# A change to a kernel

A Trainium2 kernel in Tile. Each change is traced through the code before it is run; then its result is given, and at the end why.

## The inputs

From the reference program:

~~~python
D_MODEL = 1024
BATCH = 1
SEQ = 1024
DEPTH = 1
PLE_DIM = 256
W_CONV = D_MODEL
CONV_GROUPS = 8
CONV_K = 31
HG_HEAD_DIM = 128
W_HGRN = D_MODEL
HG_HEADS = W_HGRN // HG_HEAD_DIM
W_MIX = W_CONV + W_HGRN
CHUNK = 64
EPS = 1e-6
W_IN_COLS = 3 * W_CONV + 4 * W_HGRN
_first_inputs = first_inputs
_narrow_inputs = first_inputs
Q_BLOCK = 128
MAX_STREAM_OFFSET = 4096
D_RNN = D_MODEL
LRU_BLOCK_W = 256
LRU_BLOCKS = D_RNN // LRU_BLOCK_W
CONV_W = 4
LRU_C = 8.0
MLA_HEADS = 16
V_HEAD = D_MODEL // MLA_HEADS
QK_NOPE = 64
QK_ROPE = 32
QK_HEAD = QK_NOPE + QK_ROPE
Q_LORA = 768
KV_LORA = 256
ROPE_THETA = 10000.0
N_BRANCH = 2
IN_SPLITS = (D_RNN, D_RNN, Q_LORA, KV_LORA, QK_ROPE, N_BRANCH * D_MODEL)
D_IN = sum(IN_SPLITS)
N_GROUPS = 4
EXPERTS_PER_GROUP = 8
N_EXPERTS = N_GROUPS * EXPERTS_PER_GROUP
TOP_K = 2
D_EXPERT = 256
MOE_BLOCK = 128
_drawn_inputs = setup_inputs
def setup_inputs(seed=0):
    out = dict(first_inputs(seed))
    for name, value in second_inputs(seed + 1).items():
        if name != "x":
            out[name + "_2"] = value
    return out
def setup_inputs(seed=0):
    import zlib
    import numpy as np
    out = dict(_drawn_inputs(seed))
    spreads = {}
    factors = {'norm_mix_g_2': 8.0,
     'w_in_2': 2.791,
     'conv_w_2': 22.648,
     'conv_b_2': 64.0,
     'lru_wa_2': 64.0,
     'lru_ba_2': 64.0,
     'lru_wx_2': 64.0,
     'lru_bx_2': 64.0,
     'lru_lambda_2': 64.0,
     'q_a_g_2': 8.0,
     'w_uq_2': 8.0,
     'kv_a_g_2': 8.0,
     'w_ukv_2': 8.0,
     'q_norm_g_2': 8.0,
     'k_norm_g_2': 8.0,
     'w_out_2': 2.752,
     'norm_ffn_g_2': 8.0,
     'router_group_w_2': 6.4,
     'router_group_b_2': 64.0,
     'router_expert_w_2': 6.262,
     'router_expert_b_2': 55.729,
     'w_gate_2': 5.892,
     'w_up_2': 5.533,
     'w_down_2': 5.532}
    for name, (base, spread) in spreads.items():
        noise = np.random.default_rng([zlib.crc32(name.encode()), seed]).standard_normal(out[name].shape)
        drawn = base * np.exp(spread * noise) if base else spread * noise
        out[name] = __import__('jax').numpy.asarray(drawn.astype(out[name].dtype))
    for name, factor in factors.items():
        out[name] = (out[name] * factor).astype(out[name].dtype)
    return out
~~~

## The kernel

This version passes the check below. Parts that the changes do not touch are left out, as marked.

~~~python
import math
from contextlib import ExitStack
import concourse.bass as bass
import concourse.tile as tile
from concourse import mybir
F32 = mybir.dt.float32
F32R = mybir.dt.float32r
BF = mybir.dt.bfloat16
I32 = mybir.dt.int32
AF = mybir.ActivationFunctionType
OP = mybir.AluOpType
AX = mybir.AxisListType
PSUM = bass.MemoryType.PSUM
DRAM = bass.MemoryType.DRAM
T = 1024
D = 1024
EPS = 1e-6
NT = T // 128
KD = D // 128
TAPS = 31
PAD = TAPS - 1
VECS = [("ln_g", 8), ("conv_w", 8 * TAPS), ("conv_b", 8), ("cn_g", 8), ("cn_b", 8), ("b_pw2", 8), ("lb", 16),
        ("on_g", 8), ("pe_g", 8), ("mix_g", 8), ("cw2", 32), ("cb2", 8), ("ba", 8), ("bx", 8), ("lam", 8),
        ("qa_g", 6), ("kva_g", 2), ("qn_g", 1), ("kn_g", 1), ("ffn_g", 8)]
VOFF = {}
# ... lines 26 to 29 left out
NV = _o
def b32(x):
    return x.bitcast(F32)
class Ctx:
    pass
def setup(tc, ctx, ins):
# ... lines 36 to 38 left out
    pool = lambda name, bufs=1, **k: ctx.enter_context(tc.tile_pool(name=name, bufs=bufs, **k))
# ... lines 40 to 45 left out
    g.ident = c.tile([128, 128], F32, name="ident")
    one = c.tile([128, 128], F32, name="one")
# ... lines 48 to 52 left out
    g.vec = c.tile([128, NV], F32, name="vec")
    nc.sync.dma_start(g.vec, ins["vecs"])
    g.mhalf = c.tile([128, 64], F32, name="mhalf")
    nc.vector.memset(g.mhalf, -0.5)
    return g
def V(g, name, i, n=1):
    return g.vec[:, VOFF[name] + i:VOFF[name] + i + n]
def pm(g):
    return g.ps.tile([128, 512], F32, name="pm", tag="pm", bufs=3)
def pa(g):
    return g.ps.tile([128, 2, 512], F32, name="pa", tag="pa", bufs=2)
def pg(g, *shape):
    return g.ps.tile([128, *shape], F32, name="pg", tag="pg", bufs=1)
def rstd(g, out, ss, inv_n, n):
    nc = g.nc
    t = g.wp.tile([128, 64], F32, name="rst", tag="rst", bufs=4)
    nc.gpsimd.tensor_scalar(t[:, :n], ss, inv_n, EPS, op0=OP.mult, op1=OP.add)
    nc.gpsimd.tensor_tensor(out, t[:, :n], g.mhalf[:, :n], op=OP.pow)
def split_psum(g, h, l, src, scale=None):
    nc = g.nc
    if scale is None:
        nc.scalar.activation(h, src, AF.Copy)
        nc.vector.tensor_tensor(l, src, b32(h), op=OP.subtract)
    else:
        nc.scalar.activation(h, src, AF.Copy, scale=scale)
        nc.vector.scalar_tensor_tensor(l, src, scale, b32(h), op0=OP.mult, op1=OP.subtract)
def piece(g, ap, a, b):
    nc = g.nc
    pool, braw, bufs = g.W
    raw = pool.tile([128, a, b], F32, name="wr", tag="wr", bufs=braw)
    h = pool.tile([128, a, b], F32R, name="wh", tag="wh", bufs=bufs)
    l = pool.tile([128, a, b], F32R, name="wl", tag="wl", bufs=bufs)
    nc.sync.dma_start(raw, ap)
    nc.scalar.activation(h, raw, AF.Copy)
    nc.vector.tensor_tensor(l, raw, b32(h), op=OP.subtract)
    return h, l
def mm3(nc, out, lh, ll, rh, rl, first, last):
    nc.tensor.matmul(out, lh, rh, start=first, stop=False)
    nc.tensor.matmul(out, lh, rl, start=False, stop=False)
    nc.tensor.matmul(out, ll, rh, start=False, stop=last)
def flat(ps):
    return ps.rearrange("p a b -> p (a b)")
def bcol(i):
    return slice((i % 4) * 128, (i % 4) * 128 + 128)
def tcol(i):
    return slice(i * 128, i * 128 + 128)
HALF = (slice(0, 512), slice(512, 1024))
def normed(g, x, sq, ss, n, gain=None):
    nc = g.nc
    nc.scalar.activation(sq, x, AF.Square, accum_out=ss[:, 0:1])
    rstd(g, ss[:, 1:2], ss[:, 0:1], 1.0 / D, 1)
    if gain is None:
        nc.vector.tensor_scalar(n, x, ss[:, 1:2], None, op0=OP.mult)
    else:
        nc.vector.scalar_tensor_tensor(n, x, ss[:, 1:2], gain, op0=OP.mult, op1=OP.mult)
def transposed(g, ns, gname, oh, ol):
    nc = g.nc
    for k in range(KD):
        p = pm(g)
        for i in range(4):
            nc.tensor.transpose(p[:, tcol(i)], ns[i][:, tcol(k)], g.ident)
        split_psum(g, oh(k), ol(k), p, V(g, gname, k))
def phase_a(g, u, gp):
    nc, tc, ins = g.nc, g.tc, g.ins
    uh, ul = u
    def z(col, evac):
        wh, wl = piece(g, ins["w_in"][col], KD, 128)
        for s in HALF:
            p = pm(g)
            for k in range(KD):
                mm3(nc, p, wh[:, k], wl[:, k], uh[:, k, s], ul[:, k, s], k == 0, k == KD - 1)
            evac(p, s)
    with ExitStack() as ctx:
        pool = lambda name, bufs=1, **k: ctx.enter_context(tc.tile_pool(name=name, bufs=bufs, **k))
        cp = pool("cp")
        hp = lambda name, bufs=1: cp.tile([128, T], F32, name=name, tag="h" + name, bufs=bufs)
        c3 = lambda a: a.rearrange("p (c t) -> p c t", t=128)
        lb0, lb1 = V(g, "lb", 0, 8), V(g, "lb", 8, 8)
        lt = cp.tile([128, 6, 8], F32, name="lt")
# ... lines 132 to 141 left out
        for m in (1, 2, 4, 8, 16, 32, 64):
            mk = cp.tile([128, 64 // m, m], F32, name=f"mk{m}")
# ... lines 144 to 148 left out
        cen = cp.tile([128, 128], F32, name="cen")
        nc.vector.tensor_scalar(cen, g.ident, -1.0 / 128, None, op0=OP.add)
        TAGS = (("qe", 2), ("ke", 2), ("vv", 2), ("at", 1))
        for grp in range(2):
            ns = []
            for i in range(4):
# ... lines 155 to 158 left out
                ss = cp.tile([128, 2], F32, name="ss", tag="nss", bufs=4)
# ... lines 160 to 164 left out
        def conv_in(i):
            sg = cp.tile([128, T], F32, name="sg", tag="sg", bufs=1)
            z(C_GLU[i], lambda p, s: nc.scalar.activation(sg[:, s], p, AF.Sigmoid))
            v = vs[i] = cp.tile([128, PAD + T], F32, name="v", tag="v", bufs=2)
            nc.gpsimd.memset(v[:, :PAD], 0.0)
            z(C_VAL[i], lambda p, s: nc.vector.tensor_tensor(v[:, PAD + s.start:PAD + s.stop], p, sg[:, s], op=OP.mult))
        def conv(i):
            v = vs.pop(i)
            acc = cp.tile([128, T], F32, name="acc", tag="acc", bufs=1)
# ... lines 174 to 181 left out
            y = cp.tile([128, T], F32, name="y", tag="y", bufs=1)
            nc.scalar.activation(y, pc, AF.Copy)
            sq = cp.tile([128, T], F32, name="sqc", tag="sqc", bufs=1)
# ... lines 185 to 188 left out
            rv = cp.tile([128, 16], F32, name="rv", tag="rv", bufs=2)
# ... lines 190 to 196 left out
            sg = cp.tile([128, T], F32, name="sgc", tag="sqc", bufs=1)
# ... lines 198 to 200 left out
        def head_in(i):
            f, ke, q, qe = hp("f", 2), hp("ke", 2), hp("q"), hp("qe", 2)
            def ev_f(p, s):
                nc.scalar.activation(f[:, s], p, AF.Sigmoid)
                nc.scalar.activation(ke[:, s], p, AF.Sigmoid, scale=-1.0)
# ... lines 206 to 208 left out
            def ev_q(p, s):
                nc.scalar.activation(q[:, s], p, AF.Sigmoid)
                nc.vector.tensor_tensor(q[:, s], p, q[:, s], op=OP.mult)
# ... lines 212 to 217 left out
            dg = cp.tile([128, 8], F32, name="dg", tag="dg", bufs=2)
            nc.vector.tensor_copy(dg, pd)
            vT, v = hp("vT"), hp("vv", 2)
            def ev_i(p, s):
                nc.scalar.activation(vT[:, s], p, AF.Copy)
                pt = pm(g)
                for c in range(s.start // 128, s.stop // 128):
                    nc.tensor.transpose(pt[:, bcol(c)], vT[:, tcol(c)], g.ident)
                nc.scalar.activation(v[:, s], pt, AF.Copy)
            z(C_I[i], ev_i)
            heads[i] = f, ke, qe, dg, v
        def head(i):
# ... lines 230 to 234 left out
            for m in (1, 2, 4, 8, 16, 32, 64):
# ... lines 236 to 251 left out
                nx = cp.tile([128, n2], F32, name=f"pr{m}", tag=f"pr{m}", bufs=1)
# ... lines 253 to 274 left out
            ss = cp.tile([128, 16], F32, name="hss", tag="hss", bufs=2)
# ... lines 276 to 280 left out
            def ev_g(p, s):
                nc.scalar.activation(gz[:, s], p, AF.Sigmoid)
                nc.vector.tensor_tensor(gz[:, s], p, gz[:, s], op=OP.mult)
# ... lines 284 to 297 left out
    for i in range(8):
        def ev(p, s):
            gt = gp.tile([128, 512], F32, name="gt", tag="gt", bufs=2)
            nc.scalar.activation(gt, p, AF.Sigmoid)
            nc.vector.tensor_tensor(gt, p, gt, op=OP.mult)
            nc.sync.dma_start(g.gt[i][:, s], gt)
        z(C_GATE[i], ev)
def load_split(g, pool, src, h, l, tag="xe", bufs=4):
    nc = g.nc
    r = pool.tile([128, T], F32, name="lsr", tag=tag, bufs=bufs)
    nc.sync.dma_start(r, src)
    nc.scalar.activation(h, r, AF.Copy)
    nc.vector.tensor_tensor(l, r, b32(h), op=OP.subtract)
def gemm_tm(g, w, act, kk, evac):
    nc = g.nc
    for nh in range(2):
        pcs = [piece(g, w[nh, q], 2, 512) for q in range(kk // 2)]
        for t in range(NT):
            p = pm(g)
            for k in range(kk):
                h, l = pcs[k // 2]
                mm3(nc, p, *act(k, t), h[:, k % 2], l[:, k % 2], k == 0, k == kk - 1)
            evac(t, nh, p)
def tok(ap, tp, nh):
    return ap[tp * 256:tp * 256 + 256, HALF[nh]].rearrange("(b p) n -> p b n", p=128)
def paired(g, pool, src, fn, after=None):
    cur = {}
    def evac(t, nh, p):
        if t % 2 == 0:
            cur[0] = pool.tile([128, 2, 512], F32, name="xe", tag="xe", bufs=4)
            if src is not None:
                g.nc.sync.dma_start(cur[0], tok(src, t // 2, nh))
        fn(cur[0][:, t % 2], t, nh, p)
        if after is not None and t % 2:
            after(cur[0], t // 2, nh)
    return evac
def nt_tile(ntp):
    return [ntp.tile([128, KD, 512], F32R, name=f"nt{s}", tag=f"nt{s}", bufs=2) for s in "hl"]
def phase_a2(g, ap, tp):
    nc, ins = g.nc, g.ins
    parts = []
    for i in range(8):
        h = ap.tile([128, T], F32R, name="ah", tag="ah", bufs=8)
        l = ap.tile([128, T], F32R, name="al", tag="al", bufs=8)
        load_split(g, tp, g.yh[i], h, l)
        parts.append((h, l))
    gemm_tm(g, ins["w_out_b"], lambda k, t: [x[:, tcol(t)] for x in parts[k]], KD,
            paired(g, tp, ins["x"], lambda x, t, nh, p: nc.vector.tensor_tensor(x, p, x, op=OP.add),
                   lambda x, tp_, nh: nc.sync.dma_start(tok(g.hp, tp_, nh), x)))
def conv_parts(g, chp, tp):
    parts = []
    for i in range(8):
        h = chp.tile([128, T], F32R, name="ch", tag="ch", bufs=8)
        l = chp.tile([128, T], F32R, name="cl", tag="cl", bufs=8)
        load_split(g, tp, g.cn[i], h, l)
        parts.append((h, l))
    return parts
def phase_pw2(g, parts, yc, tp):
    nc, ins = g.nc, g.ins
    for c in range(8):
        if c % 4 == 0:
            pcs = [piece(g, ins["w_pw2"][c // 4, q], 2, 512) for q in range(4)]
        gt = tp.tile([128, T], F32, name="gt", tag="xe", bufs=4)
# ... lines 361 to 372 left out
def phase_b(g, yc, ntp):
    nc, tc, ins = g.nc, g.tc, g.ins
    with ExitStack() as ctx:
        pool = lambda name, bufs=1, **k: ctx.enter_context(tc.tile_pool(name=name, bufs=bufs, **k))
        bp = pool("b")
        h = bp.tile([128, NT, D], F32, name="h")
        fg = bp.tile([128, D], F32, name="fg")
# ... lines 380 to 383 left out
        pt = []
        for k in range(2):
            ph = bp.tile([128, T], F32R, name=f"ph{k}")
            pl = bp.tile([128, T], F32R, name=f"pl{k}")
            load_split(g, bp, ins["pT"][k], ph, pl)
            pt.append((ph, pl))
        def norm(grp, gname):
            ns = []
            for i in range(4):
                sq = bp.tile([128, D], F32, name="sq", tag="sq", bufs=1)
                ss = bp.tile([128, 2], F32, name="ss", tag="nss", bufs=8)
                n = bp.tile([128, D], F32, name="n", tag="xe", bufs=4)
                normed(g, h[:, grp * 4 + i], sq, ss, n)
                ns.append(n)
            u = nt_tile(ntp)
            transposed(g, ns, gname, lambda k: u[0][:, k], lambda k: u[1][:, k])
            return u
# ... lines 401 to 405 left out
        def add_gate(x, t, nh, p):
            gt = bp.tile([128, 512], F32, name="gt", tag="gt", bufs=2)
            nc.scalar.activation(gt, p, AF.Sigmoid)
            nc.vector.tensor_tensor(gt, x, gt, op=OP.mult)
            nc.vector.tensor_tensor(h[:, t, HALF[nh]], h[:, t, HALF[nh]], gt, op=OP.add)
        gemm_tm(g, ins["w_pg"], sel(nt), KD, paired(g, bp, g.pe, add_gate))
        un = []
        for grp in range(2):
            for i in range(4):
                t = grp * 4 + i
                sq = bp.tile([128, D], F32, name="sq", tag="sq", bufs=1)
                ss = bp.tile([128, 2], F32, name="ss", tag="nss", bufs=8)
# ... lines 418 to 421 left out
def projector(g, un):
    nc = g.nc
    def proj(col, evac, m=128):
        wh, wl = piece(g, g.ins["w_in2"][col], KD, 128)
        for half in range(2):
            ah, al = un[half]
            p = pm(g)
            for k in range(KD):
                mm3(nc, p[:m], wh[:, k, :m], wl[:, k, :m], ah[:, k], al[:, k], k == 0, k == KD - 1)
            evac(p, HALF[half])
    return proj
def phase_c1(g, proj):
    nc, tc, ins = g.nc, g.tc, g.ins
    with ExitStack() as ctx:
        cp = ctx.enter_context(tc.tile_pool(name="c1", bufs=1))
        sp = cp.tile([128, 8, 8], F32, name="sp")
# ... lines 438 to 455 left out
        w4 = lambda name, bufs=2, dt=F32: cp.tile([128, T], dt, name=name, tag=name, bufs=bufs)
        def conv_in(blk):
            r = []
            for j in range(2):
                i = blk * 2 + j
                xp = cp.tile([128, 3 + T], F32, name="xp", tag="xp", bufs=2)
# ... lines 462 to 472 left out
            return r
        def gates(blk, xs):
            ws = [piece(g, ins[n][blk], 2, 256) for n in ("wa", "wx")]
            rs, gi = [], []
            for (wh, wl), bn, nm, o in zip(ws, ("ba", "bx"), ("lr", "li"), (rs, gi)):
                for j in range(2):
                    r = w4(nm, 2)
                    for s in HALF:
                        p = pm(g)
                        for k in range(2):
                            mm3(nc, p, wh[:, k, tcol(j)], wl[:, k, tcol(j)], xs[k][1][:, s], xs[k][2][:, s], k == 0, k == 1)
                        nc.scalar.activation(r[:, s], p, AF.Sigmoid, bias=V(g, bn, blk * 2 + j))
                    o.append(r)
            hs, avs = [], []
            for j in range(2):
                i = blk * 2 + j
                th, av = w4("th", 2), w4("av", 2)
                nc.scalar.activation(th, rs[j], AF.Tanh, scale=sp8[:, i:i + 1])
                nc.scalar.activation(av, rs[j], AF.Exp, scale=nsp8[:, i:i + 1])
                nc.vector.tensor_tensor(rs[j], av, av, op=OP.mult)
                nc.vector.scalar_tensor_tensor(rs[j], rs[j], 1.0, th, op0=OP.add, op1=OP.mult)
                hs.append(th), avs.append(av)
            for j in range(2):
                nc.scalar.activation(rs[j], rs[j], AF.Sqrt)
                nc.vector.tensor_tensor(gi[j], gi[j], xs[j][0], op=OP.mult)
                nc.vector.tensor_tensor(gi[j], gi[j], rs[j], op=OP.mult)
                nc.vector.tensor_tensor_scan(hs[j], avs[j], gi[j], 0.0, op0=OP.mult, op1=OP.add)
            return hs
# ... lines 501 to 519 left out
def phase_c2(g, proj, qc, kvc, small):
    nc, tc = g.nc, g.tc
    with ExitStack() as ctx:
        cp = ctx.enter_context(tc.tile_pool(name="c2", bufs=1))
        rope_tables(g, cp, small)
        kp = cp.tile([128, T], F32, name="kp")
# ... lines 526 to 529 left out
        kt = cp.tile([128, 3, 8, 32], F32, name="kt")
# ... lines 531 to 535 left out
        for nm, cs in (("kv", (6, 7)), ("q", range(6))):
            pv = pg(g, 6, 8)
            for c in cs:
                o, k, gn = (qc, c, V(g, "qa_g", c)) if c < 6 else (kvc, c - 6, V(g, "kva_g", c - 6))
                sq = cp.tile([128, T], F32, name="sq", tag="sq", bufs=2)
                def ev(p, s):
                    nc.scalar.activation(sq[:, s], p, AF.Square)
                    split_psum(g, o[0][:, k, s], o[1][:, k, s], p, gn)
# ... lines 544 to 546 left out
            if nm == "kv":
                nc.vector.tensor_reduce(st[:, 1], pv[:, 0:2].rearrange("p c t -> p t c"), axis=AX.X, op=OP.add)
                rstd(g, small["rkv"], st[:, 1], 1.0 / 256, 8)
            else:
                nc.vector.tensor_reduce(st[:, 0], pv.rearrange("p c t -> p t c"), axis=AX.X, op=OP.add)
                nc.vector.tensor_scalar(st[:, 0], st[:, 0], 1.0 / 768, EPS, op0=OP.mult, op1=OP.add)
                nc.vector.tensor_scalar(small["eq"], st[:, 0], EPS, None, op0=OP.mult)
def rope(g, pool, out, x, tab, shape, eng=None):
    nc = g.nc
    eng = eng or nc.vector
    x1, x2 = x[..., 0:16], x[..., 16:32]
    c1, s2, s1, c2 = tab
    ta = pool.tile(shape, F32, name="ra", tag="ra", bufs=1)
    tb = pool.tile(shape, F32, name="rb", tag="rb", bufs=1)
    eng.tensor_tensor(ta, x1, c1, op=OP.mult)
    eng.tensor_tensor(tb, x2, s2, op=OP.mult)
    eng.tensor_tensor(tb, ta, tb, op=OP.subtract)
    eng.tensor_tensor(ta, x1, s1, op=OP.mult)
    eng.tensor_tensor(out[..., 16:32], x2, c2, op=OP.mult)
    eng.tensor_tensor(out[..., 16:32], out[..., 16:32], ta, op=OP.add)
    eng.tensor_copy(out[..., 0:16], tb)
FREQ = [float.fromhex(x) for x in (
    "0x1.0000000000000p+0", "0x1.1feb340000000p-1", "0x1.43d1360000000p-2", "0x1.6c310e0000000p-3",
# ... lines 570 to 573 left out
def rope_tables(g, pool, small):
    nc, ins = g.nc, g.ins
    assert abs(sum(PI2) - 2 * math.pi) < 1e-13
    pi = pool.tile([128, 8], I32, name="posi")
    nc.sync.dma_start(pi, ins["pos"])
    pf = pool.tile([128, 8], F32, name="posf")
    nc.vector.tensor_copy(pf, pi)
    ang = pool.tile([128, 8, 16], F32, name="ang")
    for i in range(16):
        nc.vector.tensor_scalar(ang[:, :, i], pf, FREQ[i], None, op0=OP.mult)
    n = pool.tile([128, 8, 16], F32, name="angn")
# ... lines 585 to 594 left out
    for nm, src in (("tq", "qn_row"), ("tk", "kn_row")):
        gr = pool.tile([128, 32], F32, name="gr" + nm)
        nc.sync.dma_start(gr, ins[src][None, :].to_broadcast([128, 32]))
        tab = []
        for j, (a, o) in enumerate(((n, 0), (ang, 16), (ang, 0), (n, 16))):
            t = small["pool"].tile([128, 8, 16], F32, name=f"{nm}{j}")
            nc.vector.tensor_tensor(t, a, gr[:, None, o:o + 16].to_broadcast([128, 8, 16]), op=OP.mult)
            tab.append(t)
        small[nm] = tab
def phase_d1(g, qc, kvc, small, other):
    nc, tc, ins = g.nc, g.tc, g.ins
    with ExitStack() as ctx:
        dp = ctx.enter_context(tc.tile_pool(name="d1", bufs=1))
        for hg in range(4):
            wk = piece(g, ins["w_ukv"][hg], 2, 512)
            wq = [piece(g, ins["w_uq"][hg, q], 2, 384) for q in range(3)]
            for tg in range(4):
                T2 = slice(tg * 2, tg * 2 + 2)
                qs = dp.tile([128, 2, 4, 96], F32, name="qs", tag="qs", bufs=3)
                kv = dp.tile([128, 2, 4, 64], F32, name="kv", tag="kv", bufs=3)
                vv = dp.tile([128, 2, 2, 128], F32, name="vv", tag="vv", bufs=3)
# ... lines 616 to 631 left out
                sq = dp.tile([128, 2, 4, 96], F32, name="sq", tag="sq", bufs=2)
                ss = dp.tile([128, 2, 2, 4], F32, name="ss", tag="ss", bufs=3)
                rr = dp.tile([128, 2, 2, 4], F32, name="rr", tag="rr", bufs=3)
                nc.scalar.activation(sq, qs, AF.Square)
                nc.vector.tensor_reduce(ss[:, 0], sq, axis=AX.X, op=OP.add)
                sk = dp.tile([128, 2, 4, 64], F32, name="sk", tag="sq", bufs=2)
                nc.scalar.activation(sk, kv, AF.Square)
                nc.vector.tensor_reduce(ss[:, 1], sk, axis=AX.X, op=OP.add)
                bc = lambda a: a[:, T2, None].to_broadcast([128, 2, 4])
                nc.vector.tensor_tensor(ss[:, 1], ss[:, 1], bc(small["kss"]), op=OP.add)
                nc.vector.scalar_tensor_tensor(ss[:, 0], ss[:, 0], 1.0 / 96, bc(small["eq"]), op0=OP.mult, op1=OP.add)
                nc.vector.tensor_scalar(ss[:, 1], ss[:, 1], 1.0 / 96, EPS, op0=OP.mult, op1=OP.add)
                f16 = lambda a: a.rearrange("p a b h -> p (a b h)")
                nc.gpsimd.tensor_tensor(f16(rr), f16(ss), g.mhalf[:, :16], op=OP.pow)
                rb = lambda j, n: rr[:, j, :, :, None].to_broadcast([128, 2, 4, n])
                nc.vector.tensor_tensor(qs, qs, rb(0, 96), op=OP.mult)
                kn = dp.tile([128, 2, 4, 96], F32, name="kn", tag="kn", bufs=2)
                nc.vector.tensor_tensor(kn[..., :64], kv, rb(1, 64), op=OP.mult)
                nc.vector.tensor_tensor(kn[..., 64:], small["kr"][:, T2, None, :].to_broadcast([128, 2, 4, 32]), rb(1, 32),
                                        op=OP.mult)
                tab = [t[:, T2, None, :].to_broadcast([128, 2, 4, 16]) for t in small["tq"]]
                rope(g, dp, qs[..., 64:], qs[..., 64:], tab, [128, 2, 4, 16])
                for hh in range(2):
                    hp = hg * 2 + hh
# ... lines 656 to 658 left out
                if hg * 4 + tg >= 8:
                    next(other)
def phase_d2(g, ld, qp, later, small, r, rt):
    nc, tc, ins = g.nc, g.tc, g.ins
    scale = 96 ** -0.5
    t4 = lambda pool, name, bufs=1, dt=F32: pool.tile([128, T], dt, name=name, tag=name, bufs=bufs)
    tiles, mt, todo = {}, {}, []
    zero = qp.tile([128, 128], F32, name="zero")
    nc.gpsimd.memset(zero, 0.0)
    qpat, kpat = (qp.tile([128, 8, 2], F32, name=n) for n in ("qpat", "kpat"))
    aux = g.wp.tile([128, 8, 2], F32, name="aux", tag="rst", bufs=4)
    def rows(out, base, op):
        nc.gpsimd.affine_select(out, out, pattern=[[-1 if op == OP.is_equal else 0, 8], [0, 2]], compare_op=op, fill=0.0,
                                base=-base, channel_multiplier=1)
    for pat, own, other, masked, base, op in ((qpat, 0, 1, -2.0 ** 100, 104, OP.is_equal), (kpat, 1, 0, 1.0, 104, OP.is_ge)):
        nc.gpsimd.memset(pat[:, :, own:own + 1], masked)
        nc.gpsimd.memset(pat[:, :, other:other + 1], 0.0)
        rows(pat, 96, OP.is_equal)
        nc.gpsimd.memset(aux, -1.0 if pat is qpat else 1.0)
        rows(aux, base, op)
        nc.gpsimd.tensor_tensor(pat, pat, aux, op=OP.add)
    further = lambda x: x[96:112].rearrange("p (b h t) -> p b h t", h=2, t=64)
    spread = lambda x: x[96:112, :, :, None].to_broadcast([16, 8, 2, 64])
    qk, mxt, vv = [], [], []
    def head_tiles(pool, i):
        qk.append([t4(pool, f"{n}{i}", 1, F32R) for n in ("qTh", "qTl", "kTh", "kTl")])
        nc.gpsimd.tensor_copy(further(qk[i][0]), spread(qpat))
        nc.gpsimd.tensor_copy(further(qk[i][2]), spread(kpat))
        mxt.append(qp.tile([128, 112], F32, name=f"mxt{i}"))
        nc.gpsimd.memset(mxt[i][:, :96], 0.0)
        nc.gpsimd.memset(mxt[i][:, 96:104], 1.0)
    def load(hp):
        tm = tiles[hp] = {}
        for nm, src, w in (("q", g.qd, 192), ("k", g.kd, 192), ("v", g.vd, 128)):
            tm[nm] = ld.tile([128, 8, w], F32, name="l" + nm, tag="l" + nm, bufs=1)
            nc.sync.dma_start(tm[nm], src[hp])
    def split_v(hp):
        h, l = (x.rearrange("p b (c d) -> p b c d", d=64)[:, :, 0:3:2] for x in vv[hp % 2])
        src = tiles[hp]["v"].rearrange("p b (c d) -> p b c d", d=64)
        nc.scalar.activation(h, src, AF.Copy)
        nc.vector.tensor_tensor(l, src, b32(h), op=OP.subtract)
    def prep(n, half):
        s = HALF[half]
        for nm, (h, l) in (("q", qk[n % 2][:2]), ("k", qk[n % 2][2:])):
            src = tiles[n // 2][nm]
            p = pm(g)
            for t in range(s.start // 128, s.stop // 128):
                nc.tensor.transpose(p[:96, bcol(t)], src[:, t, n % 2 * 96:n % 2 * 96 + 96], g.ident)
            split_psum(g, h[:96, s], l[:96, s], p[:96], small[nm + "g"][:96])
    def largest(n, qb):
        qh, _, kh, _ = qk[n % 2]
        nk = (qb + 1) * 128
        ps = flat(pa(g)) if nk > 512 else pm(g)
        for c in range(0, nk, 512):
            w = max(256, min(512, nk - c))
            nc.tensor.matmul(ps[:, c:c + w], qh[:104, tcol(qb)], kh[:104, c:c + w], start=True, stop=True)
        nc.vector.tensor_reduce(mxt[n % 2][:, 104 + qb:105 + qb], ps[:, :nk], axis=AX.X, op=OP.max)
    def shift(n):
        p = pm(g)
        nc.tensor.transpose(p[:112, :128], mxt[n % 2], g.ident)
        m = p[96:112, :128].rearrange("p (h t) -> p h t", h=2)
        nc.vector.tensor_tensor(further(qk[n % 2][0]), m[:, None].to_broadcast([16, 8, 2, 64]), spread(qpat), op=OP.mult)
    STEPS = [(c, kb) for c in range(2) for kb in range(0, 4 * c + 4, 2)]
    NS = len(STEPS)
    off = lambda c, kb: max(0, kb - 4 * c) * 128
    def scores(i):
        n = i // NS
        c, k0 = STEPS[i % NS]
        qh, ql, kh, kl = qk[n % 2]
        ps = pa(g)
        P = dp.tile([128, 2, 512], F32, name="P", tag="P", bufs=2)
        h = dp.tile([128, 2, 512], F32R, name="pth", tag="pth", bufs=3)
        l = dp.tile([128, 2, 512], F32R, name="ptl", tag="ptl", bufs=3)
        for j in range(2):
            o = min(off(c, k0 + j), 256)
            q, k = slice(c * 512 + o, c * 512 + 512), tcol(k0 + j)
            x = ps[:, j, o:]
            nc.tensor.matmul(x, kh[:112, k], qh[:112, q], start=True, stop=False)
            nc.tensor.matmul(x, kh[:96, k], ql[:96, q], start=False, stop=False)
            nc.tensor.matmul(x, kl[:96, k], qh[:96, q], start=False, stop=True)
        if off(c, k0 + 1) == 0:
            cuts = [lambda x: flat(x)]
        else:
            cuts = [lambda x, j=j: x[:, j, off(c, k0 + j):] for j in range(2)]
        for f in cuts:
            nc.scalar.activation(f(P), f(ps), AF.Exp, scale=scale)
            nc.scalar.activation(f(h), f(P), AF.Copy)
            nc.vector.tensor_tensor(f(l), f(P), b32(f(h)), op=OP.subtract)
        if off(c, k0 + 1) == 384:
            for x in (h, l):
                nc.gpsimd.tensor_copy(x[:, 1, 256:384], zero)
        return h, l
    po, ybs = {}, {}
    def values(i, pt):
        n = i // NS
        hp, hh = n // 2, n % 2
        c, k0 = STEPS[i % NS]
        if k0 == 0:
            po[0] = pg(g, 512)
        if hh == 0 and i % NS == 0:
            ybs[hp] = t4(dp, "yb", 2), t4(dp, "sm")
        vh, vl = vv[hp % 2]
        w = slice(hh * 64, hh * 64 + 128)
        last = 4 * c + 3
        for j in range(2):
            kb = k0 + j
            o = min(off(c, kb), 256)
            mm3(nc, po[0][:, o:], vh[:, kb, w], vl[:, kb, w], pt[0][:, j, o:], pt[1][:, j, o:], kb == 0, kb == last)
        if k0 + 1 == last:
            a, b = (slice(0, 64), slice(64, 128))[::1 - 2 * hh]
            yb, sm = ybs[hp]
            nc.scalar.activation(yb[a, HALF[c]], po[0][a], AF.Copy)
            nc.scalar.activation(sm[b, HALF[c]], po[0][b], AF.Copy)
    gm = {}
    def gates(hp):
        gm[hp] = [op_.tile([128, T], F32, name=n, tag="wr", bufs=2) for n in ("g1", "m0")]
        nc.sync.dma_start(gm[hp][0], g.g1[hp])
        nc.sync.dma_start(gm[hp][1], g.m0[hp])
    def split(hp, yb):
        while todo:
            add_out(*todo.pop(0))
        h, l = mt[hp] = t4(op_, "mth", 2, F32R), t4(op_, "mtl", 2, F32R)
        nc.scalar.activation(h, yb, AF.Copy)
        nc.vector.tensor_tensor(l, yb, b32(h), op=OP.subtract)
    def finish(hp):
        yb, sm = ybs[hp]
        g1, m0 = gm.pop(hp)
        eng = nc.vector if hp == 7 else nc.gpsimd
        yield
        p = pm(g)[:, :16].rearrange("p (t h) -> p t h", h=2)
        for t in range(NT):
            nc.tensor.matmul(p[:, t], sm[:, tcol(t)], g.ident[:, 0:65:64], start=True, stop=True)
        rs = dp.tile([128, 8, 2], F32, name="rs", tag="rs", bufs=2)
        for h in range(2):
            nc.vector.reciprocal(rs[:, :, h], p[:, :, 1 - h])
        re = dp.tile([128, 8, 2, 64], F32, name="re")
        nc.gpsimd.tensor_copy(re, rs[:, :, :, None].to_broadcast([128, 8, 2, 64]))
        yield
        for s in HALF:
            p = pm(g)
            for t in range(s.start // 128, s.stop // 128):
                nc.tensor.transpose(p[:, bcol(t)], re[:, t].rearrange("p a b -> p (a b)"), g.ident)
            nc.vector.tensor_tensor(yb[:, s], p, yb[:, s], op=OP.mult)
            yield
        eng.tensor_tensor(yb, yb, g1, op=OP.mult)
        eng.tensor_tensor(yb, yb, m0, op=OP.add)
        if hp % 2 == 0:
            return
        split(hp - 1, ybs.pop(hp - 1)[0])
        yield
        yield
        split(hp, ybs.pop(hp)[0])
        pcs = [piece(g, ins["w_out2"][nh, hp // 2], 2, 512) for nh in range(2)]
        todo.extend((hp, pcs, t, nh) for t in range(NT) for nh in range(2))
    def add_out(hp, pcs, t, nh):
        p = pm(g)
        for k in range(2):
            a = mt[hp - 1 + k]
            mm3(nc, p, a[0][:, tcol(t)], a[1][:, tcol(t)], pcs[nh][0][:, k], pcs[nh][1][:, k], k == 0, k == 1)
        x = acc[:, t, HALF[nh]]
        nc.vector.tensor_tensor(x, p, x, op=OP.add)
    load(0)
    head_tiles(qp, 0)
    yield
    for half in range(2):
        prep(0, half)
        yield
    for qb in range(4):
        largest(0, qb)
        largest(0, 7 - qb)
        yield
    shift(0)
    yield
    op_, dp, acc = later()
    g.W = op_, 2, 2
    pts = {0: scores(0)}
    head_tiles(dp, 1)
    for i in range(2):
        vv.append([dp.tile([128, 8, 192], F32R, name=f"v{n}{i}", tag=f"v{n}{i}") for n in "hl"])
        for x, c in zip(vv[i], (g.one, zero)):
            nc.gpsimd.tensor_copy(x[:, :, 64:128], c[:, None, :64].to_broadcast([128, 8, 64]))
    split_v(0)
    for t in range(NT):
        nc.sync.dma_start(acc[:, t], g.x2[tcol(t), :])
    ends = []
    total = 16 * NS
    for i in range(total + 1):
        n, s = divmod(i, NS)
        if n < 15:
            if s < 2:
                prep(n + 1, s)
            if s == 1 and n % 2 == 0 and n < 14:
                load(n // 2 + 1)
                split_v(n // 2 + 1)
            for qb in ((), (0,), (1, 7), (2, 6), (3, 5, 4), ())[s]:
                largest(n + 1, qb)
            if s == 5:
                shift(n + 1)
        if n < 16 and n % 2 and s == 2:
            gates(n // 2)
        if ends and next(ends[0], 0) == 0:
            ends.pop()
        if i:
            values(i - 1, pts.pop(i - 1))
            if s == 0 and n and n % 2 == 0:
                ends.append(finish(n // 2 - 1))
        if s and todo and i < total:
            add_out(*todo.pop(0))
        if i + 1 < total:
            pts[i + 1] = scores(i + 1)
    for _ in ends.pop():
        pass
    e = router_in(g, ld, dp, acc, r)
    for _ in range(2):
        add_out(*todo.pop(0))
    for t in range(NT):
        while todo and todo[0][2] == t + 1:
            add_out(*todo.pop(0))
        if t == 6:
            route_group(g, ld, r, 0)
# ... lines 879 to 881 left out
NE = 32
NB = 48
BIG = float(1 << 20)
def router_consts(g, rp):
    nc = g.nc
    r = {}
    def iota(name, pat, base=0, cm=0):
        t = rp.tile([128] + [n for _, n in pat], F32, name=name)
        nc.gpsimd.iota(t, pattern=pat, base=base, channel_multiplier=cm, allow_small_or_imprecise_dtypes=True)
        r[name] = t
# ... lines 892 to 897 left out
    for n in ("tri", "onb"):
        r[n] = rp.tile([128, 128], BF, name=n)
    nc.vector.memset(r["onb"], 1.0)
    nc.vector.tensor_scalar(r["tri"], r["row"], r["part"], None, op0=OP.is_gt)
    r["b"] = rp.tile([128, 36], F32, name="rbias")
    nc.sync.dma_start(r["b"], g.ins["b_rt"][None, :].to_broadcast([128, 36]))
    r["lg"] = rp.tile([128, 8, 36], F32, name="lg")
    r["m"] = rp.tile([128, 3, 8], F32, name="rmx")
    r["oe"] = rp.tile([128, 8, 2, 32], F32, name="oe")
    r["ob"] = rp.tile([128, 8, 32], BF, name="ob")
    r["cnt"] = rp.tile([128, 32], F32, name="cnt")
    r["rkk"] = rp.tile([128, 2, 8], F32, name="rkk")
    return r
def route_group(g, rp, r, t0):
# ... lines 912 to 914 left out
    til = lambda name, *s: rp.tile([128, 4, *s], F32, name=name, tag="r" + name, bufs=1)
# ... lines 916 to 918 left out
    lg = r["lg"][:, ts]
    bcast = lambda a, *s: a.to_broadcast([128, 4, *s])
    v.tensor_tensor(lg, pl, bcast(r["b"][:, None, :], 36), op=OP.add)
    j, top, oh, ok = til("j", 8), til("top"), til("oh", 4), til("ok", 2, 8)
    def first(x, n, mx, one):
        rev = bcast(r[f"rev{n}"][:, None, :], n)
        v.tensor_reduce(mx, x, axis=AX.X, op=OP.max)
        v.tensor_tensor(j[:, :, :n], x, bcast(mx[:, :, None], n), op=OP.is_equal)
        v.tensor_tensor(j[:, :, :n], j[:, :, :n], rev, op=OP.mult)
        v.tensor_reduce(top, j[:, :, :n], axis=AX.X, op=OP.max)
        v.tensor_tensor(one, rev, bcast(top[:, :, None], n), op=OP.is_equal)
# ... lines 930 to 943 left out
    for t in range(4):
        for s in range(t0 + t + 1):
            nc.tensor.matmul(prk[:, t], r["tri"] if s == t0 + t else r["onb"], r["ob"][:, s], start=s == 0,
                             stop=s == t0 + t)
    f2 = lambda a: a.rearrange("p t k e -> p t (k e)")
# ... lines 949 to 958 left out
def route_slots(g, r, rt):
    nc = g.nc
    pt = pm(g)
    for t in range(NT):
        for k in range(2):
            nc.tensor.matmul(pt[:, :96], r["pl"][:, t, k], r["bk"][:, t, :, k], start=t == 0 and k == 0,
                             stop=t == NT - 1 and k == 1)
    slot_tokens(g, r, pt, rt["tok"][:, :32], 32)
    pc = pm(g)
    for s in range(NT):
        nc.tensor.matmul(pc[:, :32], r["onb"], r["ob"][:, s], start=s == 0, stop=s == NT - 1)
    nc.vector.tensor_copy(r["cnt"], pc[:, :32])
def slot_tokens(g, r, pt, out, n):
    nc = g.nc
    td = r["td"] = r["pool"].tile([128, 3, 32], F32, name="td", tag="td", bufs=2)
    td = td[:, :, :n]
    nc.vector.tensor_copy(td, pt[:, :3 * n].rearrange("p (a b) -> p a b", a=3))
    nc.vector.scalar_tensor_tensor(out, td[:, 0], 128.0, td[:, 1], op0=OP.mult, op1=OP.add)
def router_in(g, ld, ep, acc, r):
    nc, ins = g.nc, g.ins
    fg = ld.tile([128, D], F32, name="fg", tag="lv", bufs=1)
    nc.sync.dma_start(fg, ins["ffn_row"][None, :].to_broadcast([128, D]))
    wr = ld.tile([128, KD, 36], F32, name="wr", tag="lk", bufs=1)
    nc.sync.dma_start(wr, ins["w_rt"])
    r["pl"] = ld.tile([128, 8, 2, 128], BF, name="plc", tag="lq", bufs=1)
    r["bk"] = ep.tile([128, 8, 3, 2, 32], BF, name="bkc", tag="yb", bufs=2)
    lt = {}
    def tile_(t):
        ss = ep.tile([128, 2], F32, name="ss", tag="nss", bufs=4)
        n = ep.tile([128, D], F32, name="n", tag=f"vh{t % 2}")
        normed(g, acc[:, t], n, ss, n, fg)
        nc.sync.dma_start(g.xn[tcol(t), :], n)
        nT = ep.tile([128, KD, 128], F32, name="nT", tag=f"vl{t % 2}")
        p = pa(g)
        for k in range(KD):
            nc.tensor.transpose(p[:, k // 4, bcol(k)], n[:, tcol(k)], g.ident)
        nc.scalar.activation(nT.rearrange("p k t -> p (k t)"), flat(p), AF.Copy)
        if t % 4 == 0:
            lt[0] = pg(g, 512)
        for k in range(KD):
            nc.tensor.matmul(lt[0][:36, bcol(t)], wr[:, k], nT[:, k], start=k == 0, stop=k == KD - 1)
        if t % 4 == 3:
            r["lt"] = ep.tile([36, 512], F32, name="lt", tag="yb", bufs=2)
            nc.scalar.activation(r["lt"], lt[0][:36], AF.Copy)
    return tile_
def route_rest(g, r, rt):
    nc, rp = g.nc, r["pool"]
    v = nc.vector
    til = lambda name, *s: rp.tile([128, *s], F32, name=name, tag=name.rstrip("01"))
    bc = lambda a, n: a[:, :, None].to_broadcast([128, 8, n])
    gm, m1, m2 = (r["m"][:, i] for i in range(3))
    ex = til("ex", 8, 4)
# ... lines 1011 to 1027 left out
    on = til("on32", 32)
# ... lines 1029 to 1035 left out
    nc.gpsimd.iota(ib, pattern=[[1, 16], [0, 32]], base=0, channel_multiplier=0, allow_small_or_imprecise_dtypes=True)
    v.tensor_tensor(ib, ib, nx[:, 2:3, :].to_broadcast([128, 16, 32]), op=OP.is_ge)
    oex = til("oex", 16)
    v.tensor_reduce(oex, ib, axis=AX.X, op=OP.add)
    v.tensor_scalar(oex, oex, 31.0, None, op0=OP.min)
    v.scalar_tensor_tensor(oex, oex, 128.0, r["part"].to_broadcast([128, 16]), op0=OP.mult, op1=OP.add)
    v.tensor_copy(rt["wi"], oex)
    ibk = til("ibk", 8, 16)
    nc.gpsimd.iota(ibk, pattern=[[0, 8], [1, 16]], base=0, channel_multiplier=0, allow_small_or_imprecise_dtypes=True)
    pt = pm(g)
    for k in range(2):
        oe = r["oe"][:, :, k]
        sel, fb, x, hi, over, sl = til(f"sel{k}", 8, 32), til(f"fb{k}", 8), til(f"x{k}", 8), til(f"hi{k}", 8), til(f"ov{k}", 8), til(f"sl{k}", 8)
        v.tensor_tensor(sel, oe, nx[:, 1:2, :].to_broadcast([128, 8, 32]), op=OP.mult)
        v.tensor_reduce(fb, sel, axis=AX.X, op=OP.add)
        v.tensor_tensor(sel, oe, r["i32"][:, None, :].to_broadcast([128, 8, 32]), op=OP.mult)
        v.tensor_reduce(x, sel, axis=AX.X, op=OP.add)
        rkk = r["rkk"][:, k]
# ... lines 1054 to 1070 left out
        v.tensor_tensor(rt["slot"][:, k], sl, lo[:, 0], op=OP.mult)
        v.scalar_tensor_tensor(rt["slot"][:, 2 + k], sl, -33.0 * 128, lo[:, 1], op0=OP.add, op1=OP.mult)
# ... lines 1073 to 1075 left out
        bk = rp.tile([128, 8, 3, 16], BF, name=f"bko{k}", tag="bko")
        v.tensor_scalar(bk[:, :, 1], ohb, r["part"], None, op0=OP.mult)
        v.tensor_copy(bk[:, :, 2], ohb)
        plo = rp.tile([128, 8, 128], BF, name=f"plo{k}", tag="plo")
# ... lines 1080 to 1082 left out
        for t in range(NT):
            nc.tensor.matmul(pt[:, :48], plo[:, t], bk[:, t].rearrange("p a b -> p (a b)"), start=k == 0 and t == 0,
                             stop=k == 1 and t == NT - 1)
    slot_tokens(g, r, pt, rt["tok"][:, 32:48], 16)
def weight_split(g, wp, raw, wraw):
    nc = g.nc
    gh = wp.tile([128, 8, 512], F32R, name="gh", tag="gh", bufs=2)
    dh = wp.tile([128, 2, D], F32R, name="dh", tag="dh", bufs=2)
    ls = []
    for i, (w, h) in enumerate((("gate", gh[..., :256]), ("up", gh[..., 256:]), ("down", dh))):
        rw = raw.tile([128, 2048], F32, name="mw", tag="mw", bufs=3)
        wraw(w, rw)
        split = lambda x: x.rearrange("p (a b) -> p a b", a=8 if i < 2 else 2)
        l = split(raw.tile([128, 2048], F32R, name="ml", tag="ml", bufs=5))
        nc.scalar.activation(h, split(rw), AF.Copy)
# ... lines 1098 to 1100 left out
def moe_in(g, mp, xsrc):
    nc = g.nc
    x = mp.tile([128, D], F32, name="mx", tag="mx", bufs=2)
    xsrc(x)
    p = pa(g)
    for j in range(8):
        nc.tensor.transpose(p[:, j // 4, bcol(j)], x.rearrange("p (d j) -> p j d", j=8)[:, j, :], g.ident)
    xh = mp.tile([128, 8, 128], F32R, name="xh", tag="mxh", bufs=2)
    xl = mp.tile([128, 8, 128], F32R, name="xl", tag="mxl", bufs=2)
    split_psum(g, flat(xh), flat(xl), flat(p))
    return xh, xl
def moe_up(g, mp, xs, ws):
# ... lines 1113 to 1121 left out
    hb = mp.tile([128, 256], F32, name="hb", tag="hb", bufs=2)
# ... lines 1123 to 1125 left out
def moe_down(g, mp, hb, ws, ydst):
    nc = g.nc
    dh, dl = ws[2:]
    pt = pg(g, 2, 128)
    for j in range(2):
        nc.tensor.transpose(pt[:, j], hb.rearrange("p (f j) -> p j f", j=2)[:, j, :], g.ident)
    hh = mp.tile([128, 2, 128], F32R, name="hh", tag="hh", bufs=2)
    hl = mp.tile([128, 2, 128], F32R, name="hl", tag="hl", bufs=2)
    split_psum(g, hh, hl, pt)
    y = mp.tile([128, D], F32, name="my", tag="my", bufs=2)
# ... lines 1136 to 1141 left out
def combine(g, wp, rt, off, res, src, k0, dst):
    nc = g.nc
    for tp in range(NT // 2):
        y = wp.tile([128, 4, D], F32, name="fy", tag="gh", bufs=2)
# ... lines 1146 to 1154 left out
def phase_m(g, acc, r, rt, out, mp, wp, raw):
# ... lines 1156 to 1160 left out
    def gather(idx):
        return lambda x: nc.gpsimd.indirect_dma_start(out=x, out_offset=None, in_=g.xn, in_offset=off(idx))
    def gathered(idx):
        return lambda w, rw: nc.gpsimd.indirect_dma_start(out=rw, out_offset=None, in_=wv[w], in_offset=off(idx))
    def prep(e):
        src = gathered(rt["wi"][:, 0:1]) if e == NE else lambda w, rw: nc.sync.dma_start(rw, wv[w][tcol(e), :])
        xs = moe_in(g, mp, gather(rt["tok"][:, e:e + 1]))
        return weight_split(g, wp, raw, src), xs
# ... lines 1169 to 1180 left out
    with tc.If(n > 0):
        cur, tmp, dst = rt["cur"], rt["tmp"], rt["dst"]
        zero = mp.tile([128, D], F32, name="zero", tag="my", bufs=2)
# ... lines 1184 to 1202 left out
def cols_in2():
    order = []
    for blk in range(4):
        i = 2 * blk
        order += [i * 128, i * 128 + 128]
        for j in (i, i + 1):
            order += [1024 + j * 128, 3104 + j * 128, 4128 + j * 128]
    return order + [2048 + j * 128 for j in range(8)]
def tile_kernel(tc, out, stages=None, **ins):
    nc = tc.nc
    with ExitStack() as ctx:
        g = setup(tc, ctx, ins)
        c = g.cst
        dr = lambda name, shape: g.dram.tile(shape, F32, name=name)
        g.cn, g.yh, g.gt = dr("cn", [8, 128, T]), dr("yh", [8, 128, T]), dr("gt", [8, 128, T])
        g.hp, g.x2, g.xn, g.pe = (dr(n, [T, D]) for n in ("hp", "x2", "xn", "pe"))
# ... lines 1219 to 1223 left out
        def opened(stack, name, side, **k):
            return stack.enter_context(tc.tile_pool(name=name, bufs=1, side=side, **k))
# ... lines 1226 to 1231 left out
        u = [up.tile([128, KD, T], F32R, name=f"u{s}") for s in "hl"]
# ... lines 1233 to 1235 left out
        small = {"st": c.tile([128, 2, 8], F32, name="st"), "eq": c.tile([128, 8], F32, name="eqv"),
                 "rkv": c.tile([128, 8], F32, name="rkv"), "kss": c.tile([128, 8], F32, name="kss"),
                 "kr": c.tile([128, 8, 32], F32, name="kr")}
        for nm in "qk":
            t = c.tile([128, 1], F32, name=nm + "g")
# ... lines 1241 to 1243 left out
        rt = {"c": c.tile([128, 4, 8], F32, name="rtc"), "slot": c.tile([128, 4, 8], I32, name="rts"),
              "tok": c.tile([128, NB], I32, name="rtt"), "wi": c.tile([128, 16], I32, name="rtw"),
              "more": c.tile([1, 1], I32, name="rtm"), "cur": c.tile([128, 2, 16], I32, name="cur"),
              "tmp": c.tile([128, 2, 16], I32, name="curt"), "dst": c.tile([128, 1], I32, name="dst")}
# ... lines 1248 to 1265 left out
        qc = [lp.tile([128, 6, T], F32R, name=f"qc{s}") for s in "hl"]
        kvc = [lp.tile([128, 2, T], F32R, name=f"kvc{s}") for s in "hl"]
# ... lines 1268 to 1273 left out
        ld = opened(d2s, "ld", "left")
        def later():
            lat.close()
            right.close()
            acc.append(opened(ctx, "acc", "right").tile([128, NT, D], F32, name="acc"))
            return opened(d2s, "w2", "left"), opened(d2s, "d2", "left"), acc[0]
# ... lines 1280 to 1289 left out
C_GLU = [6 * i for i in range(8)]
C_VAL = [6 * i + 1 for i in range(8)]
C_F = [6 * i + 2 for i in range(8)]
C_Q = [6 * i + 3 for i in range(8)]
C_I = [6 * i + 4 for i in range(8)]
C_G = [6 * i + 5 for i in range(8)]
C_GATE = [48 + i for i in range(8)]
def cols_in():
    order = []
    for i in range(8):
        order += [8 + i, i, 32 + i, 24 + i, 40 + i, 48 + i]
    return order + [16 + i for i in range(8)]
def blocks(w, cols):
    import numpy as np
    k, n = w.shape
    return np.ascontiguousarray(w.reshape(k // 128, 128, n // cols, cols).transpose(2, 1, 0, 3))
# ... lines 1306 to 1308 left out
    def col(v):
        v = v.reshape(-1)
        return v.reshape(-1, 128).T
    def pad(v):
        o = np.zeros((128, 1), v.dtype)
        o[:v.size, 0] = v.reshape(-1)
        return o
# ... lines 1316 to 1330 left out
    def pieces(w):
        k, n = w.shape
        return w.reshape(k // 256, 2, 128, n // 512, 512).transpose(3, 0, 2, 1, 4)
# ... lines 1334 to 1352 left out
    wr = np.concatenate([a["router_group_w_2"][0], a["router_expert_w_2"][0]], axis=1)
# ... lines 1354 to 1358 left out
def kernel(**inputs):
# ... lines 1360 to 1364 left out
    for name, a in pack(inputs).items():
        arrays["in_" + name] = a
        args[name] = nc.dram_tensor("in_" + name, a.shape, mybir.dt.from_np(a.dtype), kind="ExternalInput").ap()
    out = nc.dram_tensor("out_0_dram", (T, D), F32, kind="ExternalOutput").ap()
# ... lines 1369 to 1373 left out
~~~

## The check

Each version is built for the chip and then run in the instruction-level simulator with its race detector on. The run must end, and the outputs must be finite and agree with the reference within bounds. A version can fail by a data race, a semaphore race, a deadlock, NaN or inf, wrong values, a read of memory that it has not written, or a refusal by the build. The simulator fills memory that was never written with NaN and refuses most reads of bytes that still belong to an earlier tile. Tile gives a tile its slot at its first write; tiles of one tag take their slots in the order in which the code first writes them, while other ready work may be reordered; a deadlock over slots is found when the kernel is built.

## Change 1, to the kernel above

~~~diff
--- before.py
+++ after.py
@@ -775,9 +775,13 @@
         nc.sync.dma_start(gm[hp][0], g.g1[hp])
         nc.sync.dma_start(gm[hp][1], g.m0[hp])
     def split(hp, yb):
-        while todo:
-            add_out(*todo.pop(0))
-        h, l = mt[hp] = t4(op_, "mth", 2, F32R), t4(op_, "mtl", 2, F32R)
+        if hp < 6:
+            while todo:
+                add_out(*todo.pop(0))
+            h, l = t4(op_, "mth", 2, F32R), t4(op_, "mtl", 2, F32R)
+        else:
+            h, l = (dp.tile([128, T], F32R, name="mt", tag="pt" + n, bufs=3) for n in "hl")
+        mt[hp] = h, l
         nc.scalar.activation(h, yb, AF.Copy)
         nc.vector.tensor_tensor(l, yb, b32(h), op=OP.subtract)
     def finish(hp):
@@ -792,7 +796,8 @@
         for h in range(2):
             nc.vector.reciprocal(rs[:, :, h], p[:, :, 1 - h])
         re = dp.tile([128, 8, 2, 64], F32, name="re")
-        nc.gpsimd.tensor_copy(re, rs[:, :, :, None].to_broadcast([128, 8, 2, 64]))
+        eng.tensor_copy(re, rs[:, :, :, None].to_broadcast([128, 8, 2, 64]))
+        yield
         yield
         for s in HALF:
             p = pm(g)
@@ -840,34 +845,40 @@
     split_v(0)
     for t in range(NT):
         nc.sync.dma_start(acc[:, t], g.x2[tcol(t), :])
+    prep(1, 0)
     ends = []
     total = 16 * NS
     for i in range(total + 1):
         n, s = divmod(i, NS)
-        if n < 15:
-            if s < 2:
-                prep(n + 1, s)
-            if s == 1 and n % 2 == 0 and n < 14:
-                load(n // 2 + 1)
-                split_v(n // 2 + 1)
-            for qb in ((), (0,), (1, 7), (2, 6), (3, 5, 4), ())[s]:
-                largest(n + 1, qb)
-            if s == 5:
-                shift(n + 1)
-        if n < 16 and n % 2 and s == 2:
-            gates(n // 2)
-        if ends and next(ends[0], 0) == 0:
-            ends.pop()
+        if n < 15 and s == 5:
+            shift(n + 1)
         if i:
             values(i - 1, pts.pop(i - 1))
-            if s == 0 and n and n % 2 == 0:
-                ends.append(finish(n // 2 - 1))
-        if s and todo and i < total:
+        if n < 15:
+            for qb in ((), (0, 7), (1, 6), (2, 5), (3, 4), ())[s]:
+                largest(n + 1, qb)
+        if s and len(todo) > (6 if n == 15 else 0):
             add_out(*todo.pop(0))
         if i + 1 < total:
             pts[i + 1] = scores(i + 1)
+        if s == 0 and n < 15:
+            prep(n + 1, 1)
+            if n % 2 == 0 and n < 14:
+                load(n // 2 + 1)
+        if s == 5 and n < 14:
+            prep(n + 2, 0)
+        if s == 2 and n < 16:
+            if n % 2:
+                gates(n // 2)
+            elif n < 14:
+                split_v(n // 2 + 1)
+        if ends and next(ends[0], 0) == 0:
+            ends.pop()
+        if s == 0 and n and n % 2 == 0:
+            ends.append(finish(n // 2 - 1))
     for _ in ends.pop():
-        pass
+        if 0 < len(todo) < 16:
+            add_out(*todo.pop(0))
     e = router_in(g, ld, dp, acc, r)
     for _ in range(2):
         add_out(*todo.pop(0))
~~~

### Trace

1. Hunks, in diff order.
- `split`: for `hp < 6` it is as before. For 6 and 7 there is no drain of `todo`, and `h, l` come from `dp` tags `pth`/`ptl` (3 slots).
- `finish`: the `re` copy moves to `eng`, and one more `yield` follows it.
- Before the loop: `prep(1, 0)` is added.
- Loop body: the order of `shift`, `values`, `largest`, `add_out`, `scores`, `prep`, `load`, `gates`, `split_v`, `next(ends[0])` and `finish` changes. `todo` keeps 6 items during n = 15.
- Tail: the last `finish` is interleaved with `add_out`.

2. `split`, new tags. `[128, T]` F32R is 4096 B, the size of `[128, 2, 512]`. `split(6)` and `split(7)` are called only from `finish(7)`, which is appended at i = 96. Are score tiles still held then? `scores(95)` is made at i = 94 and popped by `values(95)` at i = 96, so all three slots come free. `mt[4]` and `mt[5]` keep their own `mth`/`mtl` slots, so remaining items of `hp = 5` still read valid tiles.

3. `finish`, operands. With `eng` as `nc.vector` for hp = 7 or gpsimd otherwise, `re` and `rs` are both SBUF tiles. The PSUM operands stay on vector (`reciprocal`, the multiply by `p`), so no GpSimd operand lies in PSUM.

4. `prep` and `largest` order. Head 1: half 0 before the loop, half 1 at n = 0, s = 0; `largest(1, ...)` starts at s = 1. `qk[1]` exists by `head_tiles(dp, 1)`. The pairs (0,7), (1,6), (2,5), (3,4) fill all eight columns, then `shift(1)` at s = 5 precedes `scores(6)`, the first of head 1. Middle trip n = 4: `prep(6, 0)` at s = 5 overwrites `qk[0]` half 0 after `scores` of head 4 (i = 24..29, last made at i = 28). Is `tiles[3]` loaded? `load(n // 2 + 1)` ran at n = 4, s = 0. Last: n = 13, s = 5 calls `prep(15, 0)`, with `tiles[7]` loaded at n = 12; n = 14, s = 0 supplies half 1.

5. `load`/`split_v`. The l-tags have one slot. `load(n // 2 + 1)` follows `prep(n + 1, 1)`, the last reader of the old q and k; the old v was read by the previous `split_v`. The new v is read at s = 2. `vv[hp % 2]` was last read by `values` of pair hp − 2, two heads earlier. These close in code order.

6. `todo` counts. NS = 2 + 4 = 6. Counting the yields of an odd `finish`: one at the start, two after `re`, two in the `HALF` loop, two between the splits, giving 7. It therefore ends on its 8th `next`. It is appended at even n, s = 0, after that trip's `next`. Calls come at s = 1..5 (five), then n + 1 at s = 0, 1, 2. For hp = 5 this is n = 13, s = 2; 3 items go in n = 13, 5 in n = 14, and 2 in n = 15, leaving 6. `finish(7)` yields 7 times in the tail, so those 6 drain before its `piece` calls; 16 new items remain for the router loop.

7. The `wr` tag. `g.W = op_, 2, 2` makes `piece` use `op_` tag `wr` with two slots, and `gates` also takes both: `op_.tile([128, T], F32, name=n, tag="wr", bufs=2) for n in ("g1", "m0")`. Does the extra yield move `piece` past the next `gates`?
- Before the change: 6 yields, so `finish(1)` (appended n = 4, s = 0) ended on its 7th `next`, at n = 5, s = 1. `gates(2)` ran at n = 5, s = 2, after both `piece` raws.
- After: the 8th `next` falls at n = 5, s = 2. In that same trip, `if s == 2 and n < 16: if n % 2: gates(n // 2)` stands above `if ends and next(ends[0], 0) == 0`. So `gates(2)` writes `g1` and `m0` first, taking both slots, and the two `piece` raws of `finish(1)` come third and fourth.

8. Can those two slots come free? `gm[2]` is read only in `finish(2)`: `eng.tensor_tensor(yb, yb, g1, op=OP.mult)` and the `m0` add. `finish(2)` is appended at n = 6, s = 0. Before that multiply it writes `pm` tiles: the `sm` matmuls and the `re` transposes, whose product goes into `yb` by `nc.vector.tensor_tensor(yb[:, s], p, yb[:, s], op=OP.mult)`.

9. Could reordering get `finish(2)` ahead? The `todo` items of hp = 1 exist from the end of n = 5, s = 2. At s = 3, `len(todo) > 0` calls `add_out`, which takes `p = pm(g)` and first writes it by `mm3` with `pcs[nh][0]`. That `wh` comes from `nc.scalar.activation(h, raw, AF.Copy)`, and `raw` has no slot. Tiles of tag `pm` are first written in code order, so every later `pm` tile waits behind this one, whatever its three slots hold. Those of `finish(2)` come later, at n = 6. Other ready work can be moved, but not these.

10. The cycle: raw of `piece` (hp 1) waits for release of `g1`; release waits for the `finish(2)` multiply; that needs `pm` tiles of `finish(2)`; those wait for the first write of the `add_out` tile; that matmul needs `wh`, hence raw. No edge depends on timing. Could `g1`'s DMA be placed after the raws? Both are tag `wr`, and `gates` writes first in code, so no.

11. Left-out lines (in `tile_kernel`, for instance) do not alter the printed tag, slot count or order. Forecast: the cycle over `wr` and `pm` is certain on every schedule, first at hp = 1, and should be found when the kernel is built. No other fault emerged from the remaining hunks, so a deadlock is expected.

Verdict before the run: it deadlocks (chance of passing: 3 in 100).

### Result

The version deadlocked.

~~~text
DeadlockException: Deadlock detected!
Tile lq_14823 (needed by I-14824, InstDMACopy from kernel.py::694) is waiting for a slot of tag 'lq' (without tag= or offset=, a tile's tag is its name) of pool 'ld' (bufs=1); all of that tag's slots are held by lq_14347.
Tile lk_14825 (needed by I-14826, InstDMACopy from kernel.py::694) is waiting for a slot of tag 'lk' (without tag= or offset=, a tile's tag is its name) of pool 'ld' (bufs=1); all of that tag's slots are held by lk_14349.
Tile wr_14647 (needed by I-14650, InstDMACopy from kernel.py::85) is waiting for a slot of tag 'wr' (without tag= or offset=, a tile's tag is its name) of pool 'w2' (bufs=2); all of that tag's slots are held by g1_14639, m0_14640.
Tile lv_15839 (needed by I-15840, InstDMACopy from kernel.py::694) is waiting for a slot of tag 'lv' (without tag= or offset=, a tile's tag is its name) of pool 'ld' (bufs=1); all of that tag's slots are held by lv_15339.
If the tiles on a line above must be live at the same time, raise bufs= for their tag or give some of them another tag.
  line 1380, in kernel: with tile.TileContext(nc) as tc:
~~~

## Trying a fix

Steps 7 to 10 already found this: wr_14647 is the raw tile of a `piece` call for hp = 1, and both `wr` slots are held by g1_14639 and m0_14640 from `gates(2)`. The waits on lq_14347, lk_14349 and lv_15339 follow from it. The repair must write the raws before `gates(2)`.

~~~diff
--- before.py
+++ after.py
@@ -868,4 +868,6 @@
         if s == 5 and n < 14:
             prep(n + 2, 0)
+        if ends and next(ends[0], 0) == 0:
+            ends.pop()
         if s == 2 and n < 16:
             if n % 2:
@@ -873,6 +875,4 @@
             elif n < 14:
                 split_v(n // 2 + 1)
-        if ends and next(ends[0], 0) == 0:
-            ends.pop()
         if s == 0 and n and n % 2 == 0:
             ends.append(finish(n // 2 - 1))
~~~

The eighth `next` at n = 5, 9 and 13, s = 2 now writes both raws before `gates` claims `wr`; the splits in `piece` release them. `finish(n // 2)` needs `g1` and `m0` only from the next head on. The remaining risk is a hidden wait: `yb` and `sm` of pair 4 are written at i = 50, before code that frees their slots, but nothing found in that releasing code depends on them. A pass is likely. Chance of passing: 85 in 100.

The patched version passed the check.

The run confirms that the new order removes the wait on `wr` and that the hidden wait feared over `yb` and `sm` does not block the build; the patched version was not run on a chip. The patch cures the fault and keeps the change, giving up only `gates` and `split_v` standing ahead of the `next`. Moving `split_v` was not needed. "The repair must write the raws before `gates(2)`" is too strong: a tag of their own for `g1` and `m0`, given room, would also break the cycle.

## Why change 1 failed

The deciding rule is the checker's stated one: tiles of one tag are first written in the order in which the code writes them, so a tile that comes later in the code cannot take a slot ahead of an earlier one. `g.W = op_, 2, 2` makes `piece` and `gates` share two slots. Before the change an odd `finish` reached `piece` one trip before the next `gates`, and within a trip the `next` stood above `values` and `scores`. The part of the cycle over `pm` rests on the code, since the message names no tile of that tag.

On a chip. The build stops while the instructions are being ordered, so no program exists and nothing reaches a chip.

The trace in hindsight. Steps 7 to 10 decided it: the yield count, the trip n = 5, s = 2, the two `wr` slots and the way back through `pm` all recount correctly, and the message confirms the two holders and the waiting raw. The `pm` part remains inferred. The patched version changes only the order inside the trip, and it passed.

Step 5 is false in "last read by `values` of pair hp − 2, two heads earlier": at n, s = 2, with hp = n // 2 + 1, that pair's last head is n − 1, one head earlier, read by `values` at s = 0 of the same n. Its closure still holds. No step rested on a left-out line; step 11 only sets them aside. The trace named no second fault, and the run showed none.

To carry over. When a change adds a `yield` to a generator or moves the `next` that drives it, recount the trip in which each of its tiles is first written against other users of the same tag. Here one more trip put `gates` ahead of `piece` on two shared slots that only a later `finish` could free.
